# A change to a kernel

A Trainium2 kernel in raw Bass. Each change is traced through the code before it is run; then its result is given, and at the end why.

## The inputs

From the reference program:

~~~python
D_MODEL = 1024
BATCH = 1
SEQ = 256
DEPTH = 2
HEAD_DIM = 64
DIL_PAIRS = ((128, 1), (512, 4), (2048, 16))
N_DIL_GROUPS = len(DIL_PAIRS)
DIL_HEADS_PER_GROUP = 4
DIL_HEADS = N_DIL_GROUPS * DIL_HEADS_PER_GROUP
SB_HEADS = 4
DIL_WIDTH = DIL_HEADS * HEAD_DIM
SB_WIDTH = SB_HEADS * HEAD_DIM
DIL_OUT_WIDTH = DIL_HEADS_PER_GROUP * HEAD_DIM
N_BRANCHES = 2
IN_COLS = 3 * DIL_WIDTH + 3 * SB_WIDTH + N_BRANCHES * D_MODEL
D_FF = 2816
CONV_WIDTH = 3
ROPE_THETA = 500000.0
ROPE_DIM = HEAD_DIM // 4
Q_BLOCK = 128
NORM_EPS = 1e-5
MAX_POS_OFFSET = 4096
MASK_VALUE = -1e30
CHUNK = 64
N_MEM = 256
EPS = 1e-6
NEG_INF = -1e30
H_A = 8
DH_A = 64
D_LAT = 128
H_IDX = 8
DH_IDX = 64
TOPK_MAX = 256
H_B = 4
DH_B = 64
H_C = 16
H_C_KV = 2
G_C = H_C // H_C_KV
DH_C = 64
WINDOW = 128
WIN_CHUNKS = WINDOW // CHUNK
BAND = (WIN_CHUNKS + 1) * CHUNK
H_X = 4
DH_X = 64
D_FF_2 = 4 * D_MODEL
N_BUCKETS = 32
MAX_DIST = 1024
H_BIAS = H_A + H_B + H_C
N_EVEN = (DEPTH + 1) // 2
N_ODD = DEPTH // 2
def setup_inputs(seed=0):
    out = dict(first_inputs(seed))
    for name, value in second_inputs(seed + 1).items():
        if name != "x":
            out[name + "_2"] = value
    return out
def setup_inputs(seed=0):
    import zlib
    import numpy as np
    out = dict(_drawn_inputs(seed))
    spreads = {}
    factors = {'od_sinks_2': 8.0}
    for name, (base, spread) in spreads.items():
        noise = np.random.default_rng([zlib.crc32(name.encode()), seed]).standard_normal(out[name].shape)
        drawn = base * np.exp(spread * noise) if base else spread * noise
        out[name] = __import__('jax').numpy.asarray(drawn.astype(out[name].dtype))
    for name, factor in factors.items():
        out[name] = (out[name] * factor).astype(out[name].dtype)
    return out
~~~

## The kernel

This version passes the check below. Parts that the changes do not touch are left out, as marked.

~~~python
from contextlib import ExitStack
import concourse.bass as bass
import numpy as np
from concourse import mybir
F32 = mybir.dt.float32
F32R = mybir.dt.float32r
BF16 = mybir.dt.bfloat16
I32 = mybir.dt.int32
ALU = mybir.AluOpType
ACT = mybir.ActivationFunctionType
AX = mybir.AxisListType
P = 128
TT = 2
SEQ = TT * P
D = 1024
KD = D // P
DEPTH = 2
# ... lines 18 to 22 left out
GC = 256
NGC = 2 * D // GC
FF1 = 2816
FB = 256
NFB = FF1 // FB
# ... lines 28 to 40 left out
O2_CHUNKS = (KD // 2, 0), (0, KD // 2)
NBUCKET = 32
NBIAS = HA + HB + HC
ODD_NORMS = (23, 26)
# ... lines 45 to 50 stand in the diff
SCALE = HD ** -0.5
EPS1, EPS2 = 1e-5, 1e-6
LAM_INIT = 0.8 - 0.6
TWO_PI = 2.0 * np.pi
# ... lines 55 to 59 left out
HALF = CH // 2
HL = 4
# ... lines 62 to 64 left out
BAND_SKEW = 16
BAND_LOADS = P // BAND_SKEW
BAND_W = 512
PITCH = 512
# ... lines 69 to 96 left out
class Plan:
    def __init__(self):
        self.chunks = []
        self.jobs = {}
# ... lines 101 to 105 left out
    def job(self, key, pieces):
        ids = []
# ... lines 108 to 113 left out
        self.jobs[key] = ids
# ... lines 115 to 119 left out
def build_network(nc, a, out):
    plan = Plan()
    def rows(w, k0, kc, c0, n):
        return w[k0 * P:(k0 + kc) * P, c0:c0 + n].rearrange("(k p) n -> p k n", p=P)
    def wide(w, c0, n, ks=(0, KD // 2)):
# ... lines 125 to 128 left out
    for l in range(DEPTH):
# ... lines 130 to 154 left out
        def down(b):
# ... lines 156 to 190 left out
        for tt in range(TT):
            plan.group(("ox", l, tt), "split")
        plan.job(("wo", l), tall(a["xa_wo_2"][l], 0, 2))
        for tt in range(TT):
# ... lines 195 to 215 left out
    GAINS_AT = 8 * (FF1 // P)
    gain_row = {}
# ... lines 218 to 222 left out
    with ExitStack() as ctx:
# ... lines 224 to 229 left out
        whi = sb("whi", [P, HL, HALF], F32R)
        wlo = sb("wlo", [P, HL, HALF], F32R)
        x = sb("x", [P, TT, D])
        act2 = sb("act2", [P, KD, 2, SEQ], F32R)
        ahi, alo = act2[:, :, 0, :], act2[:, :, 1, :]
        mhi = sb("mhi", [P, KD, SEQ], F32R)
        mlo = sb("mlo", [P, KD, SEQ], F32R)
# ... lines 237 to 240 left out
        o_nat = sb("o_nat", [P, TT, D])
# ... lines 242 to 254 left out
        ps = ctx.enter_context(nc.psum_tensor("ps", [P, 8, 512], F32))
        band_dram = nc.dram_tensor("band", [NBIAS, BAND_SKEW * (PITCH + 1) + PITCH], F32, kind="Internal").ap()
# ... lines 257 to 259 left out
        gates = region[:, 0:4096].rearrange("p (t n) -> p t n", t=TT)
# ... lines 261 to 296 left out
        x_in = sem("x_in")
        x_rest_in = sem("x_rest_in")
# ... lines 299 to 311 left out
        lo_done = sem("lo_done")
        pe_out = sem("pe_out")
# ... lines 314 to 329 left out
        gate_done = sem("gate_done")
# ... lines 331 to 341 left out
        o_ready = sem("o_ready")
# ... lines 343 to 349 left out
        cols_out = sem("cols_out")
        sb_o = sem("sb_o")
        mixed = sem("mixed")
# ... lines 353 to 383 left out
        def yb(tt, c):
            return 2 * tt + c % 2
# ... lines 386 to 473 left out
        for k, us in stages:
            for i, d in enumerate(us):
                if d["wide"]:
                    eng = ("dve", "act")[i % 2]
                else:
                    eng = ("dve", "dve", "dve", "act")[i // 2] if d["deep"] else ("dve", "dve", "act")[len(copied_by) // 2 % 3]
                n_copies[eng] += d["wide"] or i % 2 == 0
                copied_by.append((eng, n_copies[eng]))
        def wait_copied(eng, u):
            by, n = copied_by[u]
            eng.wait_ge(at_yd if by == "dve" else at_ya, n)
        x_after, total = {}, 0
        for key in [k for l in range(DEPTH) for k in (("mix", l), ("ffn", l))] + [("final", 0)] + \
                [k for l in range(DEPTH) for k in (("y2", l), ("yx", l), ("ym", l))]:
            total += 2 * TT if key[0] == "yx" else 2
            x_after[key] = total
        def x_count(what, l=0):
            return x_after[what, l]
# ... lines 492 to 499 stand in the diff
            if tt == c == 1:
                eng.wait_ge(pe_out, 4 * plan.jobs["wo", l][0] + 4)
            else:
                eng.wait_ge(wo_out, 3 * l + 2 * tt + c + 1)
        def gate_bank(l, c):
            return 9 - plan.groups["y1", l, "b"] % 2 - 4 if c in (1, 3) else 7
        def wait_turned(eng, n, f=1):
            eng.wait_ge(pe_out, 4 * n + 3 + f)
# ... lines 508 to 517 left out
        def evs_act2(l, what, j=0):
# ... lines 519 to 522 left out
            place = IN2_ORDER[l % 2].index(j) if what == "in2" else 0
# ... lines 524 to 528 left out
        o_counts = {k: 2 * (i + 1) for i, k in enumerate(order)}
# ... lines 530 to 576 left out
        def group_ready(eng, key):
            eng.wait_ge(pe_grp, plan.groups[key] + 1)
        @block.sync
        def _(sp):
            sp.dma_start(ident, a["cst"][:, C_ID:C_ID + P]).then_inc(ident_in, 16)
            x_src = a["x"][0].rearrange("(t p) d -> p t d", p=P)
            first = plan.chunks[0][2][0][2]
# ... lines 584 to 612 left out
        def _(pool):
# ... lines 614 to 616 left out
            def root(key, n_sums, mean=False, src=None, dst=None):
# ... lines 618 to 624 left out
                src = ss[:, i, 0:TT] if src is None else src
# ... lines 626 to 631 left out
            def band_load(h0, n, i):
                at = BAND_SKEW * i
                src = bass.AP(band_dram.tensor, h0 * line + P - 1 - at, [[PITCH, BAND_SKEW], [line, n], [1, SEQ]])
                pool.dma_start(band[at:at + BAND_SKEW, 0:n, :], src).then_inc(band_in, 16)
            for l in range(DEPTH):
# ... lines 637 to 651 left out
                row = rstd_row.unsqueeze(1).to_broadcast([P, 2, SEQ])
# ... lines 653 to 674 left out
            for l in range(DEPTH):
                if l > 0:
                    pool.wait_ge(x_ready, x_count("ym", l - 1))
                    pool.dma_start(gain_b[:], a["norm_g_2"][l, 1].partition_broadcast(P)).then_inc(gainb_in, 16)
                    root(("x2", l), 2)
                if l % 2 == 0:
# ... lines 681 to 687 left out
                    for qt, (o, t) in enumerate(parts):
                        pool.wait_ge(diff_taken, 4 * TT * (l // 2) + 2 * (TT + qt + 1))
                        step(nc.gpsimd.tensor_tensor(o, o, t, ALU.add))
                        nc.gpsimd.tensor_tensor(t, o, o, ALU.mult).then_inc(diff_sq, 1)
# ... lines 692 to 699 left out
                    for qt, (o, t) in enumerate(parts):
                        nc.gpsimd.tensor_tensor(o, o, r[:, qt].unsqueeze(2).to_broadcast([P, HB, P]), ALU.mult).then_inc(diff_ready, 1)
                for k, key in enumerate(("y2", "yx", "ym")):
                    if key == "ym" and l + 1 < DEPTH:
                        pool.dma_start(o_nat[:], a["mem_2"][0].rearrange("(t p) d -> p t d", p=P)).then_inc(mem_in, 16)
# ... lines 705 to 714 left out
                    pool.wait_ge(x_ready, x_count(key, l))
# ... lines 716 to 719 left out
        def _(pe):
            def half_chunk(n, h, hi, lo, k0, outs, first, final, stream=None, at=(0, 0), middle=None):
                kc, cols, _ = plan.chunks[n]
                kh, m = kc // 2, 2 * n + h
                if stream:
                    place = stream["place"]((k0 + (h + 1) * kh - 1) // 2)
                    stream["need"](place)
                pe.wait_ge(lo_done, m + 1)
                wh = whi[:, m % HL, 0:kh * cols].rearrange("p (k n) -> p k n", k=kh)
                wl = wlo[:, m % HL, 0:kh * cols].rearrange("p (k n) -> p k n", k=kh)
                for tt in range(TT):
                    rows_ = slice(tt * P, tt * P + P)
                    for k in range(kh):
                        kx = k0 + h * kh + k
                        for c0, w, bank in outs[tt]:
                            o = ps[:, bank, at[tt]:at[tt] + w]
                            nc.tensor.matmul(o, hi[:, kx, rows_], wh[:, k, c0:c0 + w], start=first and h == 0 and k == 0 and (tt == 0 or at[1] == 0),
                                             stop=False)
                        for c0, w, bank in outs[tt]:
                            o = ps[:, bank, at[tt]:at[tt] + w]
                            nc.tensor.matmul(o, hi[:, kx, rows_], wl[:, k, c0:c0 + w], start=False, stop=False)
                        for c0, w, bank in outs[tt]:
                            o = ps[:, bank, at[tt]:at[tt] + w]
                            mm = nc.tensor.matmul(o, lo[:, kx, rows_], wh[:, k, c0:c0 + w], start=False,
                                                  stop=final and h == 1 and k == kh - 1 and (tt == 1 or at[1] == 0))
                    mm.then_inc(pe_out, 1)
# ... lines 746 to 752 stand in the diff
                    place = stream["place"]
                    stream["need"](place(2 * h))
                pe.wait_ge(lo_done, m + 1)
                kh, cols = KD // 2, 2 * P
                wh = whi[:, m % HL, :].rearrange("p (k n) -> p k n", k=kh)
                wl = wlo[:, m % HL, :].rearrange("p (k n) -> p k n", k=kh)
                step = 2 if stream else kh
                for k0 in range(0, kh, step):
                    if stream and k0:
                        stream["need"](place(2 * h + 1))
                    for f in range(2):
# ... lines 764 to 768 left out
                        for k in range(k0, k0 + step):
                            kx = kh * h + k
                            mm = nc.tensor.matmul(top, wl[:, k, w], act2[:, kx, 0], start=False, stop=kx == KD - 1)
                        if k0 + step == kh:
                            mm.then_inc(pe_out, 1)
            def turned_chunk(n, bank0, stream=None):
                for h in range(2):
                    turned_half(n, h, bank0, stream)
            def spread_row(key, l):
                pe.wait_ge(rstd_ready, rs_count[key, l])
                for tt in range(TT):
# ... lines 780 to 814 stand in the diff
                        half_chunk(i, h, hi, lo, k0 + 2 * j, outs, first and j == 0, final and j == len(ids) - 1, stream)
                        if between and 2 * j + h == len(ids) - 1:
                            between()
            def group_bank(key):
# ... lines 819 to 826 left out
            def turn_blocks(key, srcs):
                bank = group_bank(key)
                for j, src in enumerate(srcs):
                    mm = nc.tensor.transpose(bank[:, j * P:j * P + P], src, ident)
                mm.then_inc(pe_grp, 1)
# ... lines 832 to 838 stand in the diff
                        t = turned[0]
                        if t == 0 and spares[0]:
                            spare(spares[0], spares[2])
                        if t % 2 == 0:
                            ready(t // 2)
                        g = gs[t]
                        turn_blocks((tag, l, g), [src[:, tt, (2 * g + b) * P:(2 * g + b + 1) * P] for b in range(2) for tt in range(TT)])
# ... lines 846 to 857 stand in the diff
                us, u0 = units_of[key], first_unit[key]
                wide_units = us[-1]["w"] > SEQ
                def scores(i):
                    pair = [(u0 + i + j, us[i + j]) for j in range(2)]
# ... lines 862 to 866 left out
                    for (c0, n, q, k), (c1, _, q1, k1) in zip(pair[0][1]["parts"], pair[1][1]["parts"]):
                        m0 = nc.tensor.matmul(scores_of(*pair[0])[:, c0:c0 + n], q, k, start=True, stop=pair[0][1]["sel"] is None)
                        m1 = nc.tensor.matmul(scores_of(*pair[1])[:, c1:c1 + n], q1, k1, start=True, stop=pair[1][1]["sel"] is None)
                    if pair[0][1]["sel"] is not None:
                        m0, m1 = [nc.tensor.matmul(scores_of(u, d), ident_b[:], d["sel"], start=False, stop=True) for u, d in pair]
                    m0.then_inc(at_s, 1)
                    m1.then_inc(at_s, 1)
                def turn(i):
# ... lines 875 to 879 left out
                    for b in range(d["w"] // P):
                        at = b * P
                        mm = nc.tensor.transpose(turned(u, d)[:, at:at + P], step_of(1536, u, d)[:, at:at + P], ident)
                    mm.then_inc(at_x, 1)
                def values(i):
# ... lines 885 to 888 left out
                    for b, v in enumerate(d["pv"]):
                        mm = nc.tensor.matmul(o, values_of(u, d)[:, b * P:b * P + P], v, start=b == 0, stop=b == len(d["pv"]) - 1)
                    mm.then_inc(at_o, 1)
# ... lines 892 to 920 left out
            def memory_stream(l):
                return stream("mem", l, o_nat, lambda h: pe.wait_ge(mem_in, 16 * (l + 1)))
# ... lines 923 to 929 left out
            for k in range(KD):
                mm = nc.tensor.transpose(bank[:, 2 * k:2 * k + 2], first_rows[:, k * P:k * P + P], ident[0:2, 0:2])
            mm.then_inc(pe_grp, 1)
            def turn_conv():
# ... lines 934 to 939 left out
                for k in range(KD):
                    mm = nc.tensor.transpose(bank[:, GAINS_AT + k * n:GAINS_AT + (k + 1) * n], gain_rows[:, k * P:k * P + P], ident[0:n, 0:n])
                mm.then_inc(pe_grp, 1)
# ... lines 943 to 950 stand in the diff
                def gate_half(f):
                    c, h = divmod(f, 2)
                    if h == 0 and c:
                        pe.wait_ge(gate_pre, 2 * (NGC * l + (c if c > 4 else c - 1)))
                    bank = gate_bank(l, c)
                    half_chunk(plan.jobs["gate", l, c][0], h, ahi, alo, 0, [[(0, GC, bank)], [(0, GC, bank)]], True, True, None, (0, GC))
# ... lines 957 to 998 left out
                def turn_branch(g):
                    c0 = 512 * ("a", "b").index(g)
                    turn_blocks(("y1", l, g), [o_nat[:, tt, c0 + b * P:c0 + (b + 1) * P] for b in range(2) for tt in range(TT)])
                for f in (6, 7):
# ... lines 1003 to 1008 stand in the diff
                    h = i - len(units_of["dil", l]) - PB_AT
# ... lines 1010 to 1028 stand in the diff
                        pe.wait_ge(a_sum, g)
                    turned_chunk(na, 6, stream)
                    if b:
                        pe.wait_ge(b_sum, g)
# ... lines 1033 to 1039 stand in the diff
                for b in range(NFB - 2):
                    up(b + 2)
                    down(b)
                if l == DEPTH - 1:
                    pe.wait_ge(b_sum, NFB * DEPTH)
                    sm = memory_stream(0)
                    sm["turn_to"](1)
# ... lines 1047 to 1052 stand in the diff
                sx = stream("x2", l, x, x_half(x_count("final") if l == 0 else x_count("ym", l - 1)))
                memory_half(l, "v", 0, 6, sm)
                if l:
                    sx["turn_to"](1)
                memory_half(l, "v", 1, 6, sm)
# ... lines 1058 to 1063 left out
                def even_group(k):
# ... lines 1065 to 1083 left out
                    elif k[0] == "idx":
# ... lines 1085 to 1088 left out
                        for i in range(2):
                            h = 4 * (g // 2) + g % 2 + 2 * i
                            b = half(h)
                            mm = nc.tensor.matmul(bank[:, i * SEQ:i * SEQ + nk], qiT[b:b + 64, h // 2, qt * P:qt * P + P],
                                                  kicT[b:b + 64, 0, 0:nk], start=True, stop=True)
                        mm.then_inc(pe_grp, 1)
                    elif k[0] == "ka":
# ... lines 1096 to 1098 left out
                        for b in range(2):
                            mm = nc.tensor.matmul(bank[:, b * SEQ:(b + 1) * SEQ], ukT[:, 2 * k[1] + b, :], kicT[:, 1, :], start=True, stop=True)
                        mm.then_inc(pe_grp, 1)
# ... lines 1102 to 1115 left out
                def in2_half(p, h):
                    j = order[p]
                    banks = in2_banks(l, p)
# ... lines 1119 to 1169 left out
                def query(tt, gs):
                    n = plan.jobs["wq", l][0]
                    for g in gs:
# ... lines 1173 to 1177 left out
                        wh, wl = (w[:, m % HL, :].rearrange("p (k n) -> p k n", k=KD // 2) for w in (whi, wlo))
                        o = ps[:, 6 + tt, 0:SEQ]
                        rows_ = slice(tt * P, tt * P + P)
                        for k in (2 * g, 2 * g + 1):
                            nc.tensor.matmul(o, mhi[:, k, rows_], wh[:, k % 4, :], start=k == 0, stop=False)
                            m0 = nc.tensor.matmul(o, mhi[:, k, rows_], wl[:, k % 4, :], start=False, stop=False)
                            m1 = nc.tensor.matmul(o, mlo[:, k, rows_], wh[:, k % 4, :], start=False, stop=k == KD - 1)
# ... lines 1185 to 1194 left out
                def cross_out(tt, c):
                    n = plan.jobs["wo", l][0]
                    o = ps[:, yxb(tt, c), :]
                    for h in range(2):
# ... lines 1199 to 1201 left out
                        wh, wl = (w[:, m % HL, 512 * c:512 * c + 512] for w in (whi, wlo))
                        xh, xl = (t[:, h, tt * P:tt * P + P] for t in (mhi, mlo))
                        nc.tensor.matmul(o, xh, wh, start=h == 0, stop=False)
                        m0 = nc.tensor.matmul(o, xh, wl, start=False, stop=False)
                        m1 = nc.tensor.matmul(o, xl, wh, start=False, stop=h == 1)
# ... lines 1207 to 1218 left out
                    def turn_to(i):
                        if i < len(steps):
                            tt, g = steps[i]
                            pe.wait_ge(x_ready, x_count("yx", l) - 3 + 2 * tt + g // 2)
                            turn_blocks(("xm", l, tt, g), [x[:, tt, (2 * g + b) * P:(2 * g + b + 1) * P] for b in range(2)])
# ... lines 1224 to 1282 left out
                for b in range(NMB):
# ... lines 1284 to 1287 left out
                    if b == NMB - 2 and l + 1 < DEPTH:
                        pe.wait_ge(m_sum, NMB * (l + 1))
                        sm = memory_stream(l + 1)
# ... lines 1291 to 1295 left out
        def _(act):
# ... lines 1297 to 1302 left out
            def split_half(m_last):
                while n_split[0] <= min(m_last, 2 * NCH - 1):
                    m = n_split[0]
                    n, h = divmod(m, 2)
                    kc, cols, _ = plan.chunks[n]
                    w = kc // 2 * cols
                    if m == 0:
                        act.wait_ge(first_half_in, 16)
                    elif h == 0 or m == 1:
                        act.wait_ge(landed[n % RAW], plan.landed[n])
                    if m >= HL:
                        act.wait_ge(pe_out, 2 * (m - HL + 1))
                    nc.scalar.copy(whi[:, m % HL, 0:w], raw[:, n % RAW, h * w:h * w + w]).then_inc(hi_done, 1)
                    n_split[0] += 1
            def split_to(n):
                split_half(2 * n + 1)
            def product(key, tt, c=1):
                wait_product(act, key, tt, c)
# ... lines 1321 to 1325 left out
            def stream_hi(tag, l, hi, row=None, gs=range(4)):
                for g in gs:
                    key = (tag, l, g)
                    group_ready(act, key)
                    bank = ps[:, bank_of(key), :]
                    if row is None:
                        nc.scalar.copy(hi[:, 2 * g:2 * g + 2, :], two(bank)).then_inc(grp_act, 1)
                    else:
                        nc.scalar.activation(hi[:, 2 * g, :], bank[:, 0:SEQ], ACT.Copy, scale=gains[:, 2 * g, row:row + 1])
                        nc.scalar.activation(hi[:, 2 * g + 1, :], bank[:, SEQ:512], ACT.Copy,
                                             scale=gains[:, 2 * g + 1, row:row + 1]).then_inc(grp_act, 1)
# ... lines 1337 to 1387 left out
            def memory_product(l, which, bank):
                act.wait_ge(rstd_ready, rs_count["mem", l])
                product(("kv", l, which), 1)
                c0 = 256 * ("k", "v").index(which)
                for tt in range(TT):
                    nc.scalar.activation(kvn[:, tt, c0:c0 + 256], ps[:, bank, 256 * tt:256 * tt + 256], ACT.Copy,
                                         scale=rstd[:, NORM["mem", l], tt:tt + 1]).then_inc(ev_act, 1)
# ... lines 1395 to 1398 left out
            nc.scalar.copy(gains[:, :, 0:2], ps[:, bank_of("gains"), 0:2 * KD].rearrange("p (k r) -> p k r", k=KD)).then_inc(grp_act, 1)
            act.wait_ge(grp_act, plan.by_number[plan.groups["gains"]][1])
            def take_conv():
# ... lines 1402 to 1404 left out
                nc.scalar.copy(gains[:, :, 2:GAIN_ROWS], bank[:, GAINS_AT:GAINS_AT + KD * (GAIN_ROWS - 2)].rearrange("p (k r) -> p k r", k=KD)
                               ).then_inc(grp_act, 1)
                group_ready(act, "bias")
                nc.scalar.activation(band_rows, ps[0:NBIAS, 4 + plan.groups["bias"] % 2, :], ACT.Copy, scale=-1.0).then_inc(grp_act, 1)
# ... lines 1409 to 1415 stand in the diff
                f0 = 2 * plan.jobs["gate", l, 0][0]
                for j in range(QKV1 // 512):
                    split_half(2 * plan.jobs["in1", l, j][-1] + 4)
                    scaled(("in1", l, j), ("x1", l), lambda tt: proj[:, tt, 512 * j:512 * j + 512], 512, [yb(0, j), yb(1, j)])
# ... lines 1420 to 1437 left out
                    nc.scalar.activation(sba(h), sba(h), ACT.Exp).then_inc(sb_att, 1)
                split_half(f0 + 10)
                take(("y1", l, "b"), blocks(mhi, 2))
# ... lines 1441 to 1453 stand in the diff
                split_half(n0 + 7)
                stream_hi("xf", l, ahi, row=gain_row["xf", l], gs=(2, 3))
                def low_a(b):
                    n, g = plan.jobs["up", l, b][0], NFB * l + b
# ... lines 1458 to 1462 left out
                def low_b(b):
# ... lines 1464 to 1466 left out
                    act.wait_ge(a_sum, NFB * l + b + 1)
# ... lines 1468 to 1484 left out
                    nc.scalar.copy(blocks(mhi, 2 * (b % 4)), ut).then_inc(uhi, 1)
                n0 = 2 * plan.jobs["down", l, NFB - 1][-1]
                if l == DEPTH - 1:
# ... lines 1488 to 1493 stand in the diff
                for c in cs:
                    for tt in range(TT):
                        product(job(c), tt, c)
                        nc.scalar.activation(junk_act[:, 2 * c + tt, :], ps[:, banks(tt, c), :], ACT.Square, scale=D ** -0.5,
                                             accum_out=ss[:, i, 2 * c + tt:2 * c + tt + 1]).then_inc(ss_ready, 1)
            for l in range(DEPTH):
# ... lines 1500 to 1510 stand in the diff
                stream_hi("x2", l, mhi, row=gain_row["x2", l], gs=(3,))
                cols = EV_COLS if even else OD_COLS
                order = IN2_ORDER[l % 2]
# ... lines 1514 to 1516 left out
                def even_take(k):
                    key = (k[0], l) + k[1:]
                    if k[0] == "idx":
# ... lines 1520 to 1525 left out
                        src = ps[:, bank_of(key), :].rearrange("p (h n) -> p h n", h=2)[:, :, 0:nk]
                        dst = relu_i[:, t % 2, :].rearrange("p (h n) -> p h n", h=2)[:, :, 0:nk]
                        nc.scalar.activation(dst, src, ACT.Relu).then_inc(grp_act, 1)
# ... lines 1529 to 1626 left out
                def up_hi(tt, g):
                    key, row = ("xm", l, tt, g), gain_row["xm", l]
# ... lines 1629 to 1664 left out
        def _(dve):
            n_split = [0]
            n_link = [0]
            def mark(ins):
                n_link[0] += 1
                ins.then_inc(chain, 1)
                return n_link[0]
            def after(n):
                dve.wait_ge(chain, n)
            def link(ins):
                after(mark(ins))
            def split_half(m_last):
                while n_split[0] <= min(m_last, 2 * NCH - 1):
                    m = n_split[0]
                    n, h = divmod(m, 2)
                    kc, cols, _ = plan.chunks[n]
                    w = kc // 2 * cols
                    dve.wait_ge(hi_done, m + 1)
                    nc.vector.tensor_tensor(wlo[:, m % HL, 0:w], raw[:, n % RAW, h * w:h * w + w],
                                            whi[:, m % HL, 0:w].bitcast(F32), ALU.subtract).then_inc(lo_done, 1)
                    n_split[0] += 1
            def split_to(n):
                split_half(2 * n + 1)
            def product(key, tt, c=1):
                wait_product(dve, key, tt, c)
# ... lines 1690 to 1693 left out
            def stream_lo(tag, l, hi, lo, row=None, gs=range(4)):
                for g in gs:
                    key = (tag, l, g)
                    hi_ready(key)
                    bank = group_bank(key)
                    if row is None:
                        at = slice(2 * g, 2 * g + 2)
                        nc.vector.tensor_tensor(lo[:, at, :], two(bank), hi[:, at, :].bitcast(F32), ALU.subtract).then_inc(grp_dve, 1)
                    else:
                        for b in range(2):
                            ins = nc.vector.scalar_tensor_tensor(out=lo[:, 2 * g + b, :], in0=bank[:, b * SEQ:(b + 1) * SEQ],
                                                                 scalar=gains[:, 2 * g + b, row:row + 1],
                                                                 in1=hi[:, 2 * g + b, :].bitcast(F32), op0=ALU.mult, op1=ALU.subtract)
                        ins.then_inc(grp_dve, 1)
# ... lines 1708 to 1766 left out
            def norm_out(key, first, n, dst, ended, sums=True, outputs=True):
# ... lines 1768 to 1777 left out
                if outputs:
                    nc.vector.tensor_tensor(dst, ps[:, bank, col:col + n * HD].rearrange("p (h d) -> p h d", d=HD),
                                            r.unsqueeze(2).to_broadcast([P, n, HD]), ALU.mult).then_inc(o_ready, 1)
# ... lines 1781 to 1791 left out
            def angles():
# ... lines 1793 to 1807 left out
                for i in range(2):
                    for cmp, lim, step in ((ALU.is_gt, pi, -TWO_PI), (ALU.is_lt, -pi, TWO_PI)):
                        link(nc.vector.tensor_scalar(wrap, arg[:, i, :], lim, step, cmp, ALU.mult))
                        link(nc.vector.tensor_tensor(arg[:, i, :], arg[:, i, :], wrap, ALU.add))
                link(nc.vector.tensor_scalar(arg, arg, pi, None, ALU.min))
                nc.vector.tensor_scalar(arg, arg, -pi, None, ALU.max).then_inc(trig_arg, 1)
            sin, cos = (small[:, 10 + i, :].rearrange("p (t f) -> p t f", t=TT).unsqueeze(2).to_broadcast([P, TT, 24, 8]) for i in range(2))
# ... lines 1815 to 1821 stand in the diff
                    split_half(m0 + 6 + tt)
                if l == 0:
                    angles()
                def take_qk(g):
                    key = ("qk1", l, g)
                    group_ready(dve, key)
                    if g in (0, 2, 6):
                        nc.vector.tensor_scalar(blocks(qT, 2 * g), group_bank(key), -SCALE, None, ALU.mult).then_inc(grp_dve, 1)
                    else:
                        nc.vector.tensor_copy(blocks(qT, 2 * g), group_bank(key)).then_inc(grp_dve, 1)
                def gate_out(c):
                    at = slice(GC * c, GC * (c + 1))
                    for tt in range(TT):
                        dve.wait_ge(pe_out, 4 * plan.jobs["gate", l, c][0] + 4)
                        nc.vector.scalar_tensor_tensor(out=gates[:, tt, at], in0=ps[:, gate_bank(l, c), GC * tt:GC * (tt + 1)],
                                                       scalar=rstd[:, NORM["x1", l], tt:tt + 1], in1=gate_bias[:, at],
                                                       op0=ALU.mult, op1=ALU.add).then_inc(gate_pre, 1)
                f0 = 2 * plan.jobs["gate", l, 0][0]
                for j in range(QKV1 // 512):
                    split_half(2 * plan.jobs["in1", l, j][-1] + 5)
                    if j == 2:
# ... lines 1843 to 1845 left out
                        x1, x2 = qk[:, :, :, 0:8], qk[:, :, :, 8:16]
# ... lines 1847 to 1856 left out
                dve.wait_ge(rstd_ready, rs_count["x1", l])
                gate_out(0)
                for h in range(HG):
# ... lines 1860 to 1862 left out
                    nc.vector.scalar_tensor_tensor(out=sba(h), in0=sbz(h), scalar=-1.0, in1=sbz(h), op0=ALU.mult, op1=ALU.max).then_inc(sb_abs, 1)
# ... lines 1864 to 1876 left out
                for tt in range(TT):
                    nc.vector.tensor_copy(o_nat[:, tt, 512:768], ps[:, 6, SEQ * tt:SEQ * (tt + 1)]).then_inc(o_ready, 1)
# ... lines 1879 to 1884 left out
                def between(i, after=False):
                    if after != (i >= len(units_of["dil", l])):
                        return
                    if i % 2 == 0 and i:
                        gate_out(3 + i // 2)
                    split_half(f0 + 10 + i)
# ... lines 1891 to 1923 stand in the diff
                        xs = x[:, tt, 512 * j:512 * j + 512]
                        ins = nc.vector.tensor_tensor(xs, xs, ps[:, yb(tt, j), :], ALU.add)
                    ins.then_inc(x_ready, 1)
                n0 = 2 * plan.jobs["out1", l, 1][0]
# ... lines 1928 to 1934 left out
                dve.wait_ge(x_ready, x_count("mix", l))
# ... lines 1936 to 1943 left out
                def sum_b(b):
                    dve.wait_ge(b_low, NFB * l + b + 1)
                    nc.vector.tensor_tensor(two(up_b), halves_of(4)[0], two(low_part), ALU.add).then_inc(b_sum, 1)
                def convolve(b):
# ... lines 1948 to 1954 left out
                    for lag in (1, 2):
                        after(n)
                        for f in range(2):
                            w = conv[:, 2 * b + f, 3 * l + 2 - lag:3 * l + 3 - lag]
                            o = cv[:, f * SEQ + lag:(f + 1) * SEQ]
                            ins = nc.vector.scalar_tensor_tensor(out=o, in0=up_as[:, f * SEQ:(f + 1) * SEQ - lag], scalar=w, in1=o,
# ... lines 1961 to 1965 left out
                def gate_up(b):
# ... lines 1967 to 1971 left out
                    nc.vector.tensor_tensor(ut, up_b, sl, ALU.mult).then_inc(u_ready, 1)
                def low_up(b):
# ... lines 1974 to 1976 left out
                    nc.vector.tensor_tensor(blocks(mlo, 2 * (b % 4)), ut, blocks(mhi, 2 * (b % 4)).bitcast(F32), ALU.subtract).then_inc(ulo, 1)
                for b in range(NFB):
# ... lines 1979 to 1993 left out
                    if b == NFB - 2 and l == DEPTH - 1:
                        memory_squares(0)
                n0 = 2 * plan.jobs["down", l, NFB - 1][-1]
                if l == DEPTH - 1:
                    memory_lo(0, n0)
# ... lines 1999 to 2004 stand in the diff
                                                             in1=xs, op0=ALU.mult, op1=ALU.add)
                    ins.then_inc(x_ready, 1)
                dve.wait_ge(x_ready, x_count("ffn", l))
            squares(("final",), lambda tt: x[:, tt, :], D, (0,), junk2)
# ... lines 2009 to 2014 left out
            dve.wait_ge(rstd_ready, rs_count["final",])
            for c in range(2):
                cs = slice(512 * c, 512 * c + 512)
                for tt in range(TT):
                    ins = nc.vector.scalar_tensor_tensor(out=x[:, tt, cs], in0=x[:, tt, cs], scalar=rstd[:, NORM["final",], tt:tt + 1],
# ... lines 2020 to 2022 left out
            def add_normed(key, l, jobs, mid=None, banks=yb, before_second=None):
# ... lines 2024 to 2031 left out
                def add(c):
                    for tt in range(TT):
                        cs = slice(512 * c, 512 * c + 512)
                        ins = nc.vector.scalar_tensor_tensor(out=x[:, tt, cs], in0=ystep[:, tt, cs], scalar=rstd[:, NORM[key, l], tt:tt + 1],
# ... lines 2036 to 2053 left out
                dve.wait_ge(x_ready, x_count(key, l))
            for l in range(DEPTH):
                even = l % 2 == 0
                nk = 2 * plan.jobs["kv", l, "v"][0]
                if l == 0:
                    dve.wait_ge(x_ready, x_count("final"))
# ... lines 2060 to 2078 left out
                def latent_out():
                    dve.wait_ge(misc_in, 16 * 4)
                    dve.wait_ge(rstd_ready, rs_count["ckv", l])
                    for tt in range(TT):
                        c = proj[:, tt, 512:640]
                        nc.vector.scalar_tensor_tensor(out=c, in0=c, scalar=rstd[:, NORM["ckv", l], tt:tt + 1], in1=akv,
                                                       op0=ALU.mult, op1=ALU.mult).then_inc(c_ready, 1)
# ... lines 2086 to 2093 left out
                def index_sum(qt, g):
# ... lines 2095 to 2098 left out
                    for i in range(2):
                        h = 4 * (g // 2) + g % 2 + 2 * i
                        ins = nc.vector.scalar_tensor_tensor(out=cand[qt][:, 0:nk], in0=relu_i[:, t % 2, i * SEQ:i * SEQ + nk],
# ... lines 2102 to 2288 left out
                def up_lo(tt, g):
                    key, row = ("xm", l, tt, g), gain_row["xm", l]
                    hi_ready(key)
                    for b in range(2):
                        ins = nc.vector.scalar_tensor_tensor(out=alo[:, 2 * g + b, tt * P:tt * P + P], in0=group_bank(key)[:, b * P:b * P + P],
# ... lines 2294 to 2378 left out
~~~

## The check

Each version is built for the chip and then run in the instruction-level simulator with its race detector on. The run must end, and the outputs must be finite and agree with the reference within bounds. A version can fail by a data race, a semaphore race, a deadlock, NaN or inf, wrong values, a read of memory that it has not written, or a refusal by the build. The simulator fills memory that was never written with NaN and refuses most reads of bytes that still belong to an earlier tile.

## Change 1, to the kernel above

~~~diff
--- before.py
+++ after.py
@@ -45,6 +45,7 @@
 DIFF_OUT = 13
 DIFF_SUMS = (27, 28)
 PB_AT = 1
+MIX_BANKS = (4, 5), (6, 7)
 WIDE_LAG, PAIR_LAG = 2, 2
 BIG = 1e30
 SENTINEL = -3e38
@@ -492,8 +493,11 @@
         by_columns = [k for l in range(DEPTH) for k in (("pa", l), ("down", l, NFB - 1))]
         by_columns += [("w2", l, NMB - 1) for l in range(DEPTH)]
         def wait_product(eng, key, tt, c=1):
-            if c == 0 and key in by_columns:
-                eng.wait_ge(cols_out, TT * by_columns.index(key) + tt + 1)
+            if key in by_columns:
+                if tt == c == 1:
+                    eng.wait_ge(pe_out, 4 * plan.jobs[key][-1] + 4)
+                else:
+                    eng.wait_ge(cols_out, 3 * by_columns.index(key) + 2 * c + tt + 1)
             else:
                 eng.wait_ge(pe_out, 4 * plan.jobs[key][-1] + 3 + tt)
         def wait_cross_out(eng, l, tt, c):
@@ -746,7 +750,7 @@
                     if middle and tt == 0:
                         middle()
                 if stream:
-                    stream["turn_to"](place + 2)
+                    stream["turn_to"](place + stream["ahead"])
             def turned_half(n, h, bank0, stream=None):
                 m = 2 * n + h
                 if stream:
@@ -780,35 +784,39 @@
                     i = NORM[key, l]
                     mm = nc.tensor.transpose(ps[:, 0, tt * P:tt * P + P], rstd[:, i, tt:tt + 1].to_broadcast([P, P]), ident)
                 mm.then_inc(row_out, 1)
-            def wide_job(key, hi, lo, banks, n=512, stream=None, before={}, ks=(0, KD // 2)):
+            def wide_job(key, hi, lo, banks, n=512, stream=None, before={}, ks=(0, KD // 2), middles={}):
                 ids = plan.jobs[key]
                 for j, i in enumerate(ids):
                     for h in range(2):
                         if 2 * j + h in before:
                             before[2 * j + h]()
-                        half_chunk(i, h, hi, lo, ks[j], [[(0, n, banks[tt])] for tt in range(TT)], j == 0, j == len(ids) - 1, stream)
-            def column_chunk(n, hi, lo, k0, bank, first):
+                        half_chunk(i, h, hi, lo, ks[j], [[(0, n, banks[tt])] for tt in range(TT)], j == 0, j == len(ids) - 1, stream,
+                                   middle=middles.get(2 * j + h))
+            def column_chunk(n, hi, lo, k0, bank, first, inside=None):
                 for c in range(2):
-                    for h in range(2):
-                        m = 2 * n + h
-                        if c == 0:
-                            pe.wait_ge(lo_done, m + 1)
-                        wh, wl = (w[:, m % HL, 512 * c:512 * c + 512] for w in (whi, wlo))
-                        for tt in range(TT):
+                    for tt in range(TT):
+                        o = ps[:, bank(tt, c), :]
+                        for h in range(2):
+                            m = 2 * n + h
+                            if c == tt == 0:
+                                pe.wait_ge(lo_done, m + 1)
+                            wh, wl = (w[:, m % HL, 512 * c:512 * c + 512] for w in (whi, wlo))
                             xh, xl = (t[:, k0 + h, tt * P:tt * P + P] for t in (hi, lo))
-                            o = ps[:, bank(tt, c), :]
                             nc.tensor.matmul(o, xh, wh, start=first and h == 0, stop=False)
-                            nc.tensor.matmul(o, xh, wl, start=False, stop=False)
-                            mm = nc.tensor.matmul(o, xl, wh, start=False, stop=h == 1)
-                            if c == 1:
-                                mm.then_inc(pe_out, 1)
+                            m0 = nc.tensor.matmul(o, xh, wl, start=False, stop=False)
+                            m1 = nc.tensor.matmul(o, xl, wh, start=False, stop=h == 1)
+                            if c == tt == 1:
+                                m0.then_inc(pe_out, 1)
+                                m1.then_inc(pe_out, 1)
                             elif h == 1:
-                                mm.then_inc(cols_out, 1)
-            def tall_job(key, hi, lo, k0, bank, first, final, between=None, stream=None):
+                                m1.then_inc(cols_out, 1)
+                        if inside and c == 1 and tt == 0:
+                            inside()
+            def tall_job(key, hi, lo, k0, bank, first, final, between=None, stream=None, inside=None):
                 ids = plan.jobs[key]
                 for j, i in enumerate(ids):
                     if key in by_columns and i == ids[-1]:
-                        column_chunk(i, hi, lo, k0 + 2 * j, bank, first and j == 0)
+                        column_chunk(i, hi, lo, k0 + 2 * j, bank, first and j == 0, inside)
                         continue
                     outs = [[(0, 512, bank(tt, 0)), (512, 512, bank(tt, 1))] for tt in range(TT)]
                     for h in range(2):
@@ -832,7 +840,7 @@
             def spare(n, bank):
                 for _ in range(n):
                     nc.tensor.matmul(ps[:, bank, :], ident_b[:], ident_b[:].unsqueeze(1).to_broadcast([P, 4, P]), start=True, stop=True)
-            def stream(tag, l, src, ready, gs=(0, 1, 2, 3), spares=(0, 0, 0)):
+            def stream(tag, l, src, ready, gs=(0, 1, 2, 3), spares=(0, 0, 0), ahead=2):
                 turned, waited = [0], [0]
                 def turn_to(i):
                     while turned[0] <= min(i, 3):
@@ -846,12 +854,12 @@
                         turned[0] += 1
                 def need(i):
                     while waited[0] <= i:
-                        turn_to(waited[0] + 1)
+                        turn_to(waited[0] + ahead - 1)
                         if waited[0] == 0 and spares[1]:
                             spare(spares[1], spares[2])
                         pe.wait_ge(grp_dve, plan.by_number[plan.groups[tag, l, gs[waited[0]]]][2])
                         waited[0] += 1
-                return dict(turn_to=turn_to, need=need, place=gs.index)
+                return dict(turn_to=turn_to, need=need, place=gs.index, ahead=ahead)
             def x_half(n):
                 return lambda h: pe.wait_ge(x_ready, n - 1 + h)
             def attention_steps(key):
@@ -943,8 +951,8 @@
                 bank = group_bank("bias")
                 nc.tensor.matmul(bank[0:NBIAS, :], work[0:NBUCKET, 3840:3840 + NBIAS], cst[0:NBUCKET, C_HOT:C_HOT + BAND_W],
                                  start=True, stop=True).then_inc(pe_grp, 1)
+            sx = stream("x1", 0, x, lambda h: pe.wait_ge((x_in, x_rest_in)[h], 16), spares=(0, 6, 0))
             for l in range(DEPTH):
-                sx = stream("x1", l, x, x_half(x_count("ffn", l - 1)) if l else lambda h: pe.wait_ge((x_in, x_rest_in)[h], 16), spares=(0, 0 if l else 6, 0))
                 def turn_qk(g):
                     c0 = 2 * P * g if g < 6 else 2304 + 2 * P * (g - 6)
                     turn_blocks(("qk1", l, g), [proj[:, tt, c0 + b * P:c0 + (b + 1) * P] for b in range(2) for tt in range(TT)])
@@ -1003,6 +1011,9 @@
                     gate_half(f)
                 pe.wait_ge(o_ready, o_counts["sb", l])
                 turn_branch("b")
+                def attended():
+                    pe.wait_ge(o_ready, o_counts["dil", l])
+                    turn_branch("a")
                 def between_heads(i):
                     if 8 + i < 2 * NGC:
                         gate_half(8 + i)
@@ -1010,19 +1021,18 @@
                     if 0 <= h < 2:
                         if h == 0:
                             pe.wait_ge(at_t, first_unit["dil", l] + len(units_of["dil", l]))
-                        half_chunk(plan.jobs["pb", l][0], h, mhi, mlo, 2, [[(0, 512, yb(tt, 0)), (512, 512, yb(tt, 1))] for tt in range(TT)], True, True)
+                        half_chunk(plan.jobs["pb", l][0], h, mhi, mlo, 2, [[(0, 512, yb(tt, 0)), (512, 512, yb(tt, 1))] for tt in range(TT)], True, True,
+                                   middle=attended if h else None)
                     if i == 1:
                         pe.wait_ge(grp_dve, plan.by_number[plan.groups["y1", l, "b"]][2])
                 attention(("dil", l), between_heads)
-                pe.wait_ge(o_ready, o_counts["dil", l])
-                turn_branch("a")
                 pe.wait_ge(grp_dve, plan.by_number[plan.groups["y1", l, "a"]][2])
                 pe.wait_ge(gate_pre, 2 * NGC * (l + 1))
-                tall_job(("pa", l), mhi, mlo, 0, lambda tt, c: 4 + 2 * c + tt, True, True)
-                sx = stream("mix", l, o_nat, lambda h: pe.wait_ge(mixed, 4 * l + 2 * h + 2))
+                sm = stream("mix", l, o_nat, lambda h: pe.wait_ge(mixed, 4 * l + 2 * h + 2), ahead=1)
+                tall_job(("pa", l), mhi, mlo, 0, lambda tt, c: MIX_BANKS[c][tt], True, True, inside=lambda: sm["turn_to"](1))
                 sf = stream("xf", l, x, x_half(x_count("mix", l)))
-                wide_job(("out1", l, 0), mhi, mlo, [yb(0, 0), yb(1, 0)], stream=sx)
-                wide_job(("out1", l, 1), mhi, mlo, [yb(0, 1), yb(1, 1)], before={2: lambda: sf["turn_to"](1)})
+                wide_job(("out1", l, 0), ahi, alo, [yb(0, 0), yb(1, 0)], stream=sm, middles={1: lambda: sm["turn_to"](2), 2: lambda: sm["turn_to"](3)})
+                wide_job(("out1", l, 1), ahi, alo, [yb(0, 1), yb(1, 1)], before={2: lambda: sf["turn_to"](1)})
                 def up(b, stream=None):
                     g, (na, nb) = NFB * l + b, plan.jobs["up", l, b]
                     if b:
@@ -1033,7 +1043,8 @@
                     turned_chunk(nb, 4)
                 def down(b):
                     pe.wait_ge(ulo, NFB * l + b + 1)
-                    tall_job(("down", l, b), mhi, mlo, 2 * (b % 4), lambda tt, c: yb(tt, c), b == 0, b == NFB - 1)
+                    tall_job(("down", l, b), mhi, mlo, 2 * (b % 4), lambda tt, c: yb(tt, c), b == 0, b == NFB - 1,
+                             inside=(lambda: sx["turn_to"](1)) if l + 1 < DEPTH else None)
                 up(0, sf)
                 spread_row("xf", l)
                 up(1)
@@ -1047,6 +1058,8 @@
                 down(NFB - 2)
                 if l == DEPTH - 1:
                     sm["turn_to"](3)
+                else:
+                    sx = stream("x1", l + 1, x, x_half(x_count("ffn", l)))
                 down(NFB - 1)
             for l in range(DEPTH):
                 even = l % 2 == 0
@@ -1409,7 +1422,8 @@
             for l in range(DEPTH):
                 m0 = 2 * plan.jobs["in1", l, 0][0]
                 for g in range(4):
-                    stream_hi("x1", l, ahi, row=gain_row["x1", l], gs=(g,))
+                    if l == 0 or g >= 2:
+                        stream_hi("x1", l, ahi, row=gain_row["x1", l], gs=(g,))
                     split_half(m0 + (g if g < 2 else g + 2))
                 def take_qk(g):
                     take(("qk1", l, g), blocks(qT, 2 * g), scale=-SCALE if g in (0, 1, 2, 6) else 1.0)
@@ -1441,13 +1455,14 @@
                 split_half(f0 + 11)
                 attention(("dil", l), each=lambda i: split_half(f0 + 10 + i))
                 act.wait_ge(gate_pre, 2 * NGC * (l + 1))
-                nc.scalar.activation(gates[:, :, D:2 * D], gates[:, :, D:2 * D], ACT.Sigmoid).then_inc(gate_done, 1)
+                for c0 in (D, 0):
+                    nc.scalar.activation(gates[:, :, c0:c0 + D], gates[:, :, c0:c0 + D], ACT.Sigmoid).then_inc(gate_done, 1)
+                split_half(f0 + 2 * NGC + 4)
                 take(("y1", l, "a"), blocks(mhi, 0))
                 split_half(f0 + 2 * NGC + 5)
-                nc.scalar.activation(gates[:, :, 0:D], gates[:, :, 0:D], ACT.Sigmoid).then_inc(gate_done, 1)
-                stream_hi("mix", l, mhi, gs=(0, 1))
+                stream_hi("mix", l, ahi, gs=(0, 1))
                 split_half(f0 + 2 * NGC + 7)
-                stream_hi("mix", l, mhi, gs=(2, 3))
+                stream_hi("mix", l, ahi, gs=(2, 3))
                 n0 = 2 * plan.jobs["out1", l, 1][0]
                 split_half(n0 + 3)
                 stream_hi("xf", l, ahi, row=gain_row["xf", l], gs=(0, 1))
@@ -1488,6 +1503,9 @@
                     memory_hi(0, n0)
                     act.wait_ge(x_ready, x_count("ffn", l))
                     nc.scalar.activation(junk2[:, D:], x[:, 1, :], ACT.Square, scale=D ** -0.5, accum_out=ss[:, NORM["final",], 1:2]).then_inc(ss_ready, 1)
+                else:
+                    split_half(n0 + 3)
+                    stream_hi("x1", l + 1, ahi, row=gain_row["x1", l + 1], gs=(0, 1))
                 split_half(n0 + 4)
             def squares(job, key, l, banks=yb, cs=(0, 1)):
                 i = NORM[key, l]
@@ -1500,11 +1518,8 @@
                 even = l % 2 == 0
                 nk = 2 * plan.jobs["kv", l, "v"][0]
                 split_half(nk + 3)
-                if l == 0:
-                    memory_product(l, "v", 6)
                 stream_hi("x2", l, mhi, row=gain_row["x2", l], gs=(0, 1))
-                if l:
-                    memory_product(l, "v", 6)
+                memory_product(l, "v", 6)
                 split_half(nk + 5)
                 stream_hi("x2", l, mhi, row=gain_row["x2", l], gs=(2,))
                 split_half(nk + 6)
@@ -1815,7 +1830,8 @@
             for l in range(DEPTH):
                 m0 = 2 * plan.jobs["in1", l, 0][0]
                 for g in range(4):
-                    stream_lo("x1", l, ahi, alo, row=gain_row["x1", l], gs=(g,))
+                    if l == 0 or g >= 2:
+                        stream_lo("x1", l, ahi, alo, row=gain_row["x1", l], gs=(g,))
                     split_half(m0 + (g if g < 2 else g + 2))
                 for tt in range(TT):
                     squares(("x1", l), lambda tt: x[:, tt, :], D, (tt,), junk2)
@@ -1891,33 +1907,32 @@
                 attention(("dil", l), between, lambda i: between(i, True))
                 for qt in range(TT):
                     norm_out(("dil", l), HG * qt, HG, heads_of(o_nat, qt, 0, HG), TT * HG)
-                def gate_b(c):
-                    for tt in range(TT):
-                        product(("pb", l), tt)
-                        gt = gates[:, tt, D + 512 * c:D + 512 * c + 512]
-                        n = mark(nc.vector.tensor_tensor(gt, ps[:, yb(tt, c), :], gt, ALU.mult))
-                    return n
-                def gate_a(c, n):
+                def gate_b(c, tt):
+                    product(("pb", l), tt)
+                    gt = gates[:, tt, D + 512 * c:D + 512 * c + 512]
+                    return mark(nc.vector.tensor_tensor(gt, ps[:, yb(tt, c), :], gt, ALU.mult))
+                def gate_a(c):
                     for tt in range(TT):
                         product(("pa", l), tt, c)
                         o = o_nat[:, tt, 512 * c:512 * c + 512]
-                        n = mark(nc.vector.tensor_tensor(o, ps[:, 4 + 2 * c + tt, :], gates[:, tt, 512 * c:512 * c + 512], ALU.mult))
-                    after(n)
-                    for tt in range(TT):
-                        o = o_nat[:, tt, 512 * c:512 * c + 512]
+                        after(mark(nc.vector.tensor_tensor(o, ps[:, MIX_BANKS[c][tt], :], gates[:, tt, 512 * c:512 * c + 512], ALU.mult)))
                         nc.vector.tensor_tensor(o, o, gates[:, tt, D + 512 * c:D + 512 * c + 512], ALU.add).then_inc(mixed, 1)
                 dve.wait_ge(gate_done, 2 * l + 1)
-                n = gate_b(0)
+                gate_b(0, 0)
                 lo_of(("y1", l, "a"), mhi, mlo, 0)
-                n1 = gate_b(1)
+                gate_b(0, 1)
+                gate_b(1, 0)
+                dve.wait_ge(gate_done, 2 * l + 2)
+                gate_a(0)
                 split_half(f0 + 2 * NGC + 4)
-                dve.wait_ge(gate_done, 2 * l + 2)
-                gate_a(0, n)
+                stream_lo("mix", l, ahi, alo, gs=(0, 1))
+                gate_b(1, 1)
+                gate_a(1)
                 split_half(f0 + 2 * NGC + 5)
-                stream_lo("mix", l, mhi, mlo, gs=(0, 1))
-                gate_a(1, n1)
+                stream_lo("mix", l, ahi, alo, gs=(2,))
+                split_half(f0 + 2 * NGC + 6)
+                stream_lo("mix", l, ahi, alo, gs=(3,))
                 split_half(f0 + 2 * NGC + 7)
-                stream_lo("mix", l, mhi, mlo, gs=(2, 3))
                 def add_out(j):
                     for tt in range(TT):
                         product(("out1", l, j), tt)
@@ -1999,6 +2014,8 @@
                 split_half(n0 + 3)
                 for c in range(2):
                     for tt in range(TT):
+                        if c == tt == 1 and l + 1 < DEPTH:
+                            stream_lo("x1", l + 1, ahi, alo, row=gain_row["x1", l + 1], gs=(0, 1))
                         product(("down", l, NFB - 1), tt, c)
                         xs = x[:, tt, 512 * c:512 * c + 512]
                         ins = nc.vector.scalar_tensor_tensor(out=xs, in0=ps[:, yb(tt, c), :], scalar=rstd[:, NORM["xf", l], tt:tt + 1],
~~~

### Trace

1. Diff, in order.
- `MIX_BANKS` names PSUM banks 4 to 7.
- `wait_product` now counts three `cols_out` increments per column job, with `pe_out` for the last tile.
- `stream` gains `ahead`. `wide_job` gains `middles`. `column_chunk` and `tall_job` gain `inside`.
- `column_chunk` changes loop order from c, h, tt to c, tt, h.
- The "x1" stream of layer 1 is created before the last `down` of layer 0.
- The turn of "y1 a" moves into the second half of "pb".
- The "mix" stream goes to `ahi`/`alo` in place of `mhi`/`mlo`, with `ahead=1`.
- ACT runs both sigmoids first, adds a split, moves "x1" groups 0 and 1 forward, and takes `memory_product` after "x2" groups 0 and 1 in both layers.
- DVE gets single-tile `gate_b`, a per-tile `gate_a`, reordered splits, and early "x1" lows.

2. Column counts. For job index q the order (c,tt) = (0,0), (0,1), (1,0) gives `m1.then_inc(cols_out, 1)` at h=1, so values 3q+1, 3q+2 and 3q+3. The wait `3 * by_columns.index(key) + 2 * c + tt + 1` yields the same three. For (1,1), h=0 adds two to `pe_out` and h=1 adds two: 4n+1 to 4n+4. The wait of `4 * plan.jobs[key][-1] + 4` is the last matmul. Every printed call on a column job passes c.

3. Does a weight slot get freed early? ACT waits `pe_out` at `2 * (m - HL + 1)`. Half 2n is free at 4n+2, which is `m1` of h=0 in the last tile, its last reader. Half 2n+1 is free at 4n+4. The Trainium skill's TensorE page says matmuls complete in program order, so earlier tiles are done too. Both `lo_done` waits fall at c == tt == 0, one per h, before the first read.

4. The "pa" job and its inside hook. PE writes banks 4, 5, 6, issues `sm["turn_to"](1)`, then writes 7. The hook waits `mixed` >= 4l+2. `gate_a(0)` increments twice and needs only `cols_out` 3q+1 and 3q+2, issued before the hook. No cycle arises there. The printed bank formula of `gate_bank` and the "bias" lines place group banks at 4 and 5. `gate_a(0)` reads them, and `after(mark(...))` waits for that read before the add that raises `mixed`. The overwrite is ordered.

5. Does the add see finished `gate_b` data? `gate_b` marks, without its own wait. The `chain` value awaited in `gate_a` is a later mark in DVE order, so the wait needs all earlier marks. (0,0), (0,1) and (1,0) precede `gate_a(0)`; (1,1) precedes `gate_a(1)`. The skill's VectorE page lists a semaphore among the things that remove the stale read of a same-engine read-after-write, and this chain supplies it.

6. "out1" and banks 0 to 3. Job 0 writes banks 0 and 2 after `need(0)`, which waits a DVE low that follows `gate_a(0)`; so banks 0 and 2 were read. Job 1 writes 1 and 3 after group 3, which needs `mixed` 4l+4, after `gate_b(1, 1)`. Trips with ahead=1: half 0 place 0 and `turn_to(1)`; half 1 place 1, middle `turn_to(2)`; half 2 place 2, middle `turn_to(3)`; half 3 place 3. At half 1 the middle waits for `gate_a(1)`. On DVE that precedes `split_half(f0 + 2 * NGC + 5)`, so the middle's wait is already met once PE's wait for lo of half +5 resolves. Lows +6 and +7 follow groups 2 and 3; DVE takes group 2, then splits +6, then takes group 3, whose turn comes after PE starts half 2. The order matches.

7. Is `ahi` still read when overwritten? "mix" is turned after all gate halves, which were its readers. "xf" groups 0 and 1 write k 0 to 3, and `before={2: ...}` issues their turn after halves 0 and 1 of "out1 1", which read exactly k 0 to 3. Groups 2 and 3 need the second `x_count("mix", l)` increment, after the whole of "out1 1". `mhi` is freed: `gate_up` results come later. The move also protects "pa", which still reads `mhi` during the hook.

8. Early "x1". At l=0, `sx` is rebound before `down(NFB-1)`, and the lambda looks it up when called. The hook waits `x_ready` at the ffn count minus 1, raised after c=0, both tiles. Groups 0 and 1 cover columns 0 to 511, which is c=0. DVE handles (1,0) on `cols_out` 3q+3, then `stream_lo` before (1,1); PE has issued the turns ahead of (1,1). ACT performs `split_half(n0 + 3)`, needing `pe_out` 2·n0, already past, then the highs. `ahi` was last read by the final `up`, whose output `down` needs through `ulo`. Layer 1 skips groups 0 and 1 in both engines, matching.

9. Names: `sm` is "mix" until the "pa" and "out1 0" calls end, then rebound to `memory_stream(0)` before its next use. No late lambda reads the wrong one.

10. "y1 a" in the "pb" half. `attended` waits `o_ready` for "dil" at i = len+2. Can this hang? DVE must reach `norm_out`, hence the last `values` must be issued before that point. The PE loop of `attention` is left out. DVE's trailing splits are `f0 + 10 + i`. `gate_half(8 + i)` with NGC=8, and `gate_out(3 + i // 2)` ending at c=7 for i=8 under the `after` rule, point to 8 units. A split at i=11 would need "pb" finished and would stall; at 10 it needs only half 0. The later explicit splits of +4 suggest that i stops sooner, but the bound is not printed. No printed line makes a cycle.

11. A second place of that kind: `gate_a(0)` now precedes DVE's `split_half(f0 + 2 * NGC + 4)`, while "pa" needs lows +2 and +3. Those are made in `between` if i reaches 9. PE's i reaches 10 by the "pb" condition; DVE's range is left out. Open, leaning safe. ACT's added split +4 needs `pe_out` for "pb" half 0, which precedes `attended`.

12. ACT sigmoids. Both follow the full `gate_pre` wait, so all pre-activations are there, and `gate_done` 2l+1 and 2l+2 keep their meanings: b half first. Both sigmoids are issued before `take` of "y1 a", and DVE's `lo_of` waits for that take; neither sigmoid waits on DVE past `gate_pre`.

13. `memory_product` at l=0. ACT now waits first for "x2" groups 0 and 1. PE turns them through `need(0)`, `turn_to(1)`, after both "v" halves; `x_count("final")` comes from DVE. A hang would need PE or DVE to await bank 6's `ev_act` before those turns. The in2 bank waits are left out. Evacuation counts are unchanged, since the stream increments `grp_act`.

14. Weighing. All printed counts, banks and buffer reuses agree. What remains is a hang resting on unseen loop bounds in step 10 or 11, or the unseen waits in step 13. The riskiest new access is the "xf" write over `ahi` during "out1 1", closed by `before={2: lambda: sf["turn_to"](1)}`. The forecast is a pass, with deadlock the main alternative.

Verdict before the run: it passes the check (chance of passing: 77 in 100).

### Result

The version passed the check. It also gave the right result on a Trainium2 chip.

## Why change 1 passed

A near version deadlocked:

~~~text
DeadlockException: Deadlock detected!
simulate(): machine quiescent with 21 timeline(s) still parked — deadlock:
  core 0 I-10250: parked on SemWait { wait: SyncWait { sync_type: semaphore, id: 124, ant_name: Some("pe_grp"), wait_mode: sem_ge_imm, wait_value: Some(26), wait_reg: None }, receive_overhead_ns: 8 }
  core 0 I-12790: parked on SemWait { wait: SyncWait { sync_type: semaphore, id: 121, ant_name: Some("hi_done"), wait_mode: sem_ge_imm, wait_value: Some(119), wait_reg: None }, receive_overhead_ns: 7 }
[cut]
~~~

From that version to this one:

~~~diff
--- before.py
+++ after.py
@@ -1505,4 +1505,5 @@
                     nc.scalar.activation(junk2[:, D:], x[:, 1, :], ACT.Square, scale=D ** -0.5, accum_out=ss[:, NORM["final",], 1:2]).then_inc(ss_ready, 1)
                 else:
+                    split_half(n0 + 3)
                     stream_hi("x1", l + 1, ahi, row=gain_row["x1", l + 1], gs=(0, 1))
                 split_half(n0 + 4)
~~~

The place that could most easily have broken is the early "x1" work at the end of layer 0. PE issues `inside=(lambda: sx["turn_to"](1))` within the last `down`. That turn waits on `x_ready`, which DVE raises in its closing loop, and DVE reaches the loop only past its own `split_half(n0 + 3)`. Each DVE split starts with `dve.wait_ge(hi_done, m + 1)`, and only ACT's `split_half` raises `hi_done`. So ACT must copy halves up to n0+3 before it blocks in `stream_hi("x1", l + 1, ...)`. The added `split_half(n0 + 3)` does that. Its slot wait is `pe_out` 2·n0, which the chunk before the last `down` meets.

The near version lacks that line. Its message shows a wait for `hi_done` to reach 119, so half 118 was not copied, likely n0+2 with n0 = 116, and a wait for `pe_grp` to reach 26, likely ACT waiting for the "x1" turn. The cycle is ACT on PE, PE on `x_ready`, DVE on ACT. PE's own wait falls in the cut part of the message.

The deciding rule comes from the code: an in-order queue must issue what its partner needs before it waits for that partner's later work. The chip pass is reported for this version; no chip run of the near version is shown.

The trace in hindsight. Step 8 decided it: it names `split_half(n0 + 3)` before the highs and gets `pe_out` 2·n0 right. It does not say why the order matters, since it omits DVE's own `split_half(n0 + 3)` ahead of the loop that raises `x_ready`. The forecast line in step 14 ranks the "xf" write over `ahi` as riskiest, while the near run broke at the "x1" turn.

Step 9 is exact only for the last layer: `memory_stream(0)` is bound under `l == DEPTH - 1`, and in layer 0 `sm` stays "mix" until layer 1 binds its own "mix" stream. Recounted: `cols_out` 3q+1 to 3q+3, the places 0 to 3 of "out1 0", and the `pe_out` waits.

Steps 10, 11 and 13 rested on left-out loop bounds and waits. The pass shows that no hang occurs at those places in the simulated run.

To carry over. When a stream's copies are moved ahead of weight splits on one engine, list which splits the other engines must have before they can produce that stream's input, and check that those splits stand before the new wait.
